# A change to a kernel

A Trainium2 kernel in Tile for eight cores. Each change is traced through the code before it is run; then its result is given, and at the end why.

## The inputs

From the reference program:

~~~python
D_MODEL = 1024
BATCH = 1
SEQ = 512
DEPTH = 1
HEAD_DIM = 64
NSA_HEADS = 6
NSA_KV_HEADS = 2
NSA_GROUP = NSA_HEADS // NSA_KV_HEADS
CMP_BLOCK = 32
CMP_STRIDE = 16
CMP_HIDDEN = 256
SLC_BLOCK = 64
SLC_TOPN = 8
WIN = 512
NSA_QB = 64
FORCE_SCORE = 1e9
DIL_PAIRS = ((128, 1), (512, 4), (2048, 16))
DIL_HPG = 2
DIL_HEADS = DIL_HPG * len(DIL_PAIRS)
DIL_QB = 128
HG_HEADS = 4
HG_DIM = 64
HG_CHUNK = 64
LB_TINY = 1e-30
D_FF = 4 * D_MODEL
PLE_DIM = 256
EPS = 1e-6
NEG = -1e30
NSA_Q_W = NSA_HEADS * HEAD_DIM
NSA_KV_W = NSA_KV_HEADS * HEAD_DIM
DIL_W = DIL_HEADS * HEAD_DIM
HG_W = HG_HEADS * HG_DIM
IN_WIDTHS = (NSA_Q_W,) + (NSA_KV_W,) * 6 + (3 * NSA_HEADS,) + (DIL_W,) * 3 + (HG_W,) * 4
IN_TOTAL = sum(IN_WIDTHS)
MIX_W = NSA_Q_W + DIL_W + HG_W
kernel_name = 'hybrid_nsa_dilated_hgrn2_parallel'
_drawn_inputs = setup_float32
def setup_float32(seed: int = 0) -> dict:
    key = jax.random.key(0)
    ks = jax.random.split(key, 18)
    f32 = jnp.float32
    def nrm(k, shape, fan_in):
        return jax.random.normal(k, shape, f32) * (fan_in ** -0.5)
    def gain(k, shape):
        return 1.0 + 0.05 * jax.random.normal(k, shape, f32)
    return {
        'x': jax.random.normal(ks[0], (BATCH, SEQ, D_MODEL), f32),
        'p': jax.random.normal(ks[1], (DEPTH, BATCH, SEQ, PLE_DIM), f32),
        'w_in': nrm(ks[2], (DEPTH, D_MODEL, IN_TOTAL), D_MODEL),
        'w_out': nrm(ks[3], (DEPTH, MIX_W, D_MODEL), MIX_W),
        'cmp_pos': 0.02 * jax.random.normal(ks[4], (DEPTH, 2, CMP_BLOCK, HEAD_DIM), f32),
        'cmp_w1': nrm(ks[5], (DEPTH, 2, CMP_BLOCK * HEAD_DIM, CMP_HIDDEN), CMP_BLOCK * HEAD_DIM),
        'cmp_w2': nrm(ks[6], (DEPTH, 2, CMP_HIDDEN, HEAD_DIM), CMP_HIDDEN),
        'hg_lb': 0.1 * jax.random.normal(ks[7], (DEPTH, HG_W), f32),
        'g_pre_mix': gain(ks[8], (DEPTH, D_MODEL)),
        'g_post_mix': gain(ks[9], (DEPTH, D_MODEL)),
        'g_pre_mlp': gain(ks[10], (DEPTH, D_MODEL)),
        'g_post_mlp': gain(ks[11], (DEPTH, D_MODEL)),
        'w_up': nrm(ks[12], (DEPTH, D_MODEL, D_FF), D_MODEL),
        'w_down': nrm(ks[13], (DEPTH, D_FF, D_MODEL), D_FF),
        'g_ple': gain(ks[14], (DEPTH, D_MODEL)),
        'w_ple_gate': nrm(ks[15], (DEPTH, D_MODEL, D_MODEL), D_MODEL),
        'w_ple_proj': nrm(ks[16], (DEPTH, PLE_DIM, D_MODEL), PLE_DIM),
    }
def setup_float32(seed=0):
    import zlib
    import numpy as np
    out = dict(_drawn_inputs(seed))
    spreads = {}
    factors = {'cmp_pos': 6.727, 'g_ple': 23.925}
    for name, (base, spread) in spreads.items():
        noise = np.random.default_rng([zlib.crc32(name.encode()), seed]).standard_normal(out[name].shape)
        drawn = base * np.exp(spread * noise) if base else spread * noise
        out[name] = jnp.asarray(drawn.astype(out[name].dtype))
    for name, factor in factors.items():
        out[name] = (out[name] * factor).astype(out[name].dtype)
    return out
def setup_inputs():
    return {k: jnp.asarray(v).astype(jnp.bfloat16) for k, v in setup_float32(0).items()}
~~~

## The kernel

This version passes the check below. Parts that the changes do not touch are left out, as marked.

~~~python
import ml_dtypes
import numpy as np
import concourse.bass as bass
from concourse import mybir
BF = mybir.dt.bfloat16
F32 = mybir.dt.float32
ALU = mybir.AluOpType
ACT = mybir.ActivationFunctionType
AX = mybir.AxisListType
G8 = [list(range(8))]
EPS = 1e-6
BIG = 1e30
NQ, NKC, NKS, NVS, NGATE = 0, 384, 640, 768, 1152
DQ, DK, DV, HQ, HF, HI, HGG = 1170, 1554, 1938, 2322, 2578, 2834, 3090
def input_shard_spec():
    eight = ("core_a", "core_b", "hbm")
    return {
        "p": (None, None, eight, None),
        "w_up": (None, None, eight),
        "w_down": (None, eight, None),
    }
def _tables():
# ... lines 23 to 29 left out
    for hf in range(2):
        t = 256 + 64 * (p // 32) + 32 * hf + p % 32
        d = t[:, None] - np.arange(512)[None, :]
        nsa[hf] = np.where(d >= 0, -d, -BIG)
    small = np.zeros((8, 128, 100), np.float32)
    dil = np.zeros((8, 128, 768), np.float32)
    for c in range(8):
# ... lines 37 to 39 left out
        for h in range(3):
            m = np.where(16 * nn[None, :] + 31 <= t[:, None], -nsl[3 * k + h] * np.abs(t[:, None] - (16 * nn[None, :] + 15.5)), -BIG)
            small[c, :, 31 * h:31 * h + 31] = m
            small[c, :, 96 + h] = nsl[3 * k + h]
# ... lines 44 to 46 left out
        ks = np.arange(512)
        d = t[:, None] - ks[None, :]
        dil[c, :, 0:512] = np.where((d >= 0) & (d <= 128), -dsl[h] * d, -BIG)
        d = t[:, None] - t[None, :]
        dil[c, :, 512:640] = np.where(d >= 0, -dsl[2 + h] * d, -BIG)
        dil[c, :, 640:768] = np.where((d >= 0) & (d % 16 == 0), -dsl[4 + h] * d, -BIG)
    msk = np.zeros((128, 7, 64), np.float32)
    for l in range(7):
        hh = 64 >> l
        ss, tt = p[:, None], p[p % (2 * hh) >= hh][None, :]
        msk[:, l, :] = (ss // (2 * hh) == tt // (2 * hh)) & (ss % (2 * hh) < hh)
    sh = np.zeros((128, 256), np.float32)
# ... lines 59 to 67 left out
def kernel(tc, ins, outs):
    nc = tc.nc
    V, S, P, T = nc.vector, nc.scalar, nc.gpsimd, nc.tensor
    nsa_np, small_np, dil_np, msk_np, sh_np, const_np = _tables()
    t_nsa = nc.inline_tensor(nsa_np, name="t_nsa")
    t_small = nc.inline_tensor(small_np, name="t_small")
    t_dil = nc.inline_tensor(dil_np, name="t_dil")
    t_msk = nc.inline_tensor(msk_np, name="t_msk")
    t_sh = nc.inline_tensor(sh_np, name="t_sh")
    t_const = nc.inline_tensor(const_np, name="t_const")
    pid = nc.partition_id()
    kv = pid // 4
    j4 = pid % 4
    hf = pid % 2
    br = (pid // 2) % 2
    hgn = pid // 2
    with (
        tc.sbuf_pool(name="sb", bufs=1) as sb,
        tc.sbuf_pool(name="wk", bufs=2) as wk,
        tc.psum_pool(name="ps", bufs=1) as psp,
    ):
        S.preload_act_table_set("natural_log_exp_and_others")
        early_cm = tc.sbuf_pool(name="early", bufs=1)
        early = early_cm.__enter__()
        def ps(name, dt=F32, tag="n"):
            return psp.tile([128, 2048 // (4 if dt == F32 else 2)], dt, name=name, tag=tag, bufs={"n": 2, "t": 1, "o": 1, "c": 1, "d": 1, "h": 2}[tag])
        persist = {"const", "wup", "wdn", "eps", "send", "recvt", "gT", "xr", "pph", "gs", "xO", "whg", "wpp", "pT",
                   "wo8", "xp", "zz", "pin", "xo", "wgt", "gl"}
        cur = [early]
        def tl(shape, name, dt=BF):
            return (sb if name in persist else cur[0]).tile(shape, dt, name=name)
        def ld(out, in_, eng=None):
            (eng or nc.sync).dma_start(out=out, in_=in_)
        W = ins["w_in"][0].rearrange("(k p) c -> p k c", p=128)
        x = tl([128, 4, 1024], "x")
        xin = ins["x"][0].rearrange("(t p) d -> p t d", p=128)
        gbc = tl([128, 1024], "gbc")
        const = tl([128, 384], "const")
        gl = tl([56, 128], "gl")
        ld(x[:, 0, :], xin[:, 0, :])
        ld(gbc[:], ins["g_pre_mix"][0:1, :].to_broadcast([128, 1024]), S)
        ld(x[:, 1, :], xin[:, 1, :])
        ld(const[:], t_const[:, :], S)
        ld(x[:, 2, :], xin[:, 2, :])
        ld(x[:, 3, :], xin[:, 3, :], S)
        ident = const[:, 0:128]
        ones1k = const[:, 128:256]
        ones64 = const[:, 256:384]
        small = tl([128, 100], "small", F32)
        wK = tl([128, 8, 256], "wK")
        wV = tl([128, 8, 320], "wV")
        wq = tl([128, 8, 192], "wq")
# ... lines 120 to 128 left out
        dilm = tl([128, 768], "dilm", F32)
        xo = tl([64, 1024], "xo")
        pin = tl([64, 256], "pin")
        whg = tl([128, 8, 256], "whg")
        wo8 = tl([128, 8, 1024], "wo8")
        wup = tl([128, 8, 512], "wup")
        wdn = tl([128, 4, 1024], "wdn")
        wpp = tl([128, 2, 1024], "wpp")
        wgt = tl([128, 8, 1024], "wgt")
        wo = ins["w_out"][0]
        ld(wV[:, :, 0:64], W[:, :, bass.ds(NVS + kv * 64 + br * 256, 64)])
# ... lines 140 to 148 left out
        for gi, nm_ in enumerate(["g_pre_mix", "g_post_mix", "g_pre_mlp", "g_post_mlp", "g_ple"]):
            ld(gl[8 * gi:8 * gi + 8, :], ins[nm_][0].rearrange("(k p) -> k p", p=128), P)
        ld(wg9[:], W[:, :, bass.ds(NGATE + kv * 9, 9)])
        ld(wcmp[:], W[:, :, bass.ds(NKC + kv * 128, 128)])
        ld(w1s[:], ins["cmp_w1"][0][bass.ds(kv, 1), :, bass.ds(j4 * 64, 64)].rearrange("o (l p) c -> p (o l) c", p=128))
        ld(gl[40:56, :], ins["cmp_pos"][0][bass.ds(kv, 1)].rearrange("o (l r) d -> (o l) (r d)", r=2))
        ld(w2s[:], ins["cmp_w2"][0][bass.ds(kv, 1), bass.ds(j4 * 64, 64), :].rearrange("o h d -> (o h) d"))
        ld(shm[:], t_sh[:, :])
# ... lines 157 to 162 left out
        for g in (1, 2):
            ld(wV[:, :, 128 + 64 * g:192 + 64 * g], W[:, :, bass.ds(DV + kv * 64 + 128 * g, 64)])
        ld(xo[:], ins["x"][0][bass.ds(pid * 64, 64), :])
        ld(pin[:], ins["p"][0, 0])
        ld(whg[:], W[:, :, HGG:HGG + 256])
        ld(wo8[:, 0, :], wo[192 * 0:192 * 0 + 128, :])
        ld(wo8[0:64, 2 + 0, :], wo[192 * 0 + 128:192 * 0 + 192, :])
        ld(wo8[64:128, 2 + 0, :], wo[640 + 64 * 0:704 + 64 * 0, :])
        ld(wo8[0:64, 4 + 0, :], wo[384 + 64 * 0:448 + 64 * 0, :])
        ld(wo8[64:128, 4 + 0, :], wo[512 + 64 * 0:576 + 64 * 0, :])
        ld(wo8[:, 6 + 0, :], wo[768 + 128 * 0:896 + 128 * 0, :])
        ld(wpp[:], ins["w_ple_proj"][0].rearrange("(k p) c -> p k c", p=128))
        eps = tl([128, 1], "eps", F32)
# ... lines 176 to 195 left out
        P.memset(vth[:], 0.0)
        zz = tl([128, 512], "zz")
        V.memset(zz[:], 0.0)
        def warm(n, src, tag):
            pw = ps("pw", tag=tag)
            for _ in range(n):
                T.matmul(pw[:], zz[:, 0:128], src, start=True, stop=True)
        warm(18, zz[:], "o")
        ssq = tl([128, 4], "ssq", F32)
        rs0 = tl([128, 4], "rs0", F32)
        xT = tl([128, 8, 512], "xT")
        nm = tl([128, 3, 512], "nm", F32)
        for h in range(3):
            P.tensor_scalar(nm[:, h, :], nsad[:], small[:, 96 + h:97 + h], None, ALU.mult)
        xgs, xns = {}, {}
        def x_s(t):
            junk = wk.tile([128, 1024], BF, name="junk", tag="junk")
            S.activation(junk[:], x[:, t, :], ACT.Square, accum_out=ssq[:, t:t + 1])
            S.activation(rs0[:, t:t + 1], ssq[:, t:t + 1], ACT.Ln, bias=eps[:], scale=1.0 / 1024)
            S.activation(rs0[:, t:t + 1], rs0[:, t:t + 1], ACT.Exp, scale=-0.5)
        def x_g(t):
            xgs[t] = wk.tile([128, 1024], BF, name="xg", tag="xg")
            V.tensor_tensor(xgs[t][:], x[:, t, :], gbc[:], ALU.mult)
        def x_n(t):
            xns[t] = wk.tile([128, 1024], BF, name="xn", tag="xn")
            V.tensor_scalar(xns[t][:], xgs[t][:], rs0[:, t:t + 1], None, ALU.mult)
        def x_t(t):
            pt = ps("pt", BF, "n")
            for k in range(8):
                T.transpose(pt[:, 128 * k:128 * k + 128], xns[t][:, 128 * k:128 * k + 128], ident)
            (S.copy if t == 2 else V.tensor_copy)(xT[:, :, 128 * t:128 * t + 128], pt[:].rearrange("p (k t) -> p k t", k=8))
        vt = tl([128, 4, 192], "vt")
        PV = {}
        def x_v(t):
            if t % 2 == 0:
                PV[0] = ps("pv", tag="d")
            pv = PV[0]
            for k in range(8):
                T.matmul(pv[:, 192 * (t % 2):192 * (t % 2) + 192], xT[:, k, 128 * t:128 * t + 128], wV[:, k, 0:192], start=(k == 0), stop=(k == 7))
            if t % 2 == 1:
                S.copy(vt[:, t - 1:t + 1, :].rearrange("p t f -> p (t f)"), pv[:, 0:384])
        with tc.manual_schedule(engines={mybir.EngineType.Activation, mybir.EngineType.DVE}):
            x_s(0), x_g(0), x_s(1), x_g(1), x_n(0), x_s(2), x_n(1), x_g(2), x_t(0), x_s(3), x_g(3), x_n(2), x_t(1), x_n(3), x_t(2), x_t(3)
        x_v(0), x_v(1), x_v(2), x_v(3)
# ... lines 240 to 251 left out
        P.tensor_copy(xO[:], xT[:, :, bass.ds(pid * 64, 64)])
        gT = tl([128, 56], "gT")
        def gain(i, a=0, b=8):
            return gT[:, 8 * i + a:8 * i + b].unsqueeze(2).to_broadcast([128, b - a, 64])
        def proj(out, w, xx):
            for k in range(8):
                T.matmul(out, w(k), xx(k), start=(k == 0), stop=(k == 7))
        def late_loads():
            P.tensor_copy(wo8[0:1, 1, 0:1], A['kca'][0:1, 0, 0:1])
            P.tensor_copy(wo8[0:1, 3, 0:1], A['kca'][0:1, 0, 0:1])
            P.tensor_copy(wo8[64:65, 3, 0:1], A['kca'][0:1, 0, 0:1])
            P.tensor_copy(wo8[0:1, 5, 0:1], A['kca'][0:1, 0, 0:1])
            P.tensor_copy(wo8[64:65, 5, 0:1], A['kca'][0:1, 0, 0:1])
            P.tensor_copy(wo8[0:1, 7, 0:1], A['kca'][0:1, 0, 0:1])
            ld(wo8[:, 1, :], wo[192 * 1:192 * 1 + 128, :])
            ld(wo8[0:64, 2 + 1, :], wo[192 * 1 + 128:192 * 1 + 192, :])
            ld(wo8[64:128, 2 + 1, :], wo[640 + 64 * 1:704 + 64 * 1, :])
            ld(wo8[0:64, 4 + 1, :], wo[384 + 64 * 1:448 + 64 * 1, :])
            ld(wo8[64:128, 4 + 1, :], wo[512 + 64 * 1:576 + 64 * 1, :])
            ld(wo8[:, 6 + 1, :], wo[768 + 128 * 1:896 + 128 * 1, :])
        A = {}
        def late_up():
            P.tensor_copy(wup[0:1, 0, 0:1], A["kca"][0:1, 0, 0:1])
            ld(wup[:], ins["w_up"][0].rearrange("(k p) c -> p k c", p=128))
        def cmp_a():
            pgl = ps("pgl", BF, "c")
            T.transpose(pgl[:, 0:56], gl[:], ident[0:56, 0:56])
            V.tensor_copy(gT[:], pgl[:, 0:56])
            pc = ps("pc", tag="c")
            proj(pc[:], lambda k: wcmp[:, k, :], lambda k: xT[:, k, :])
            yield
            S.copy(kcs[0:64, 0, :], pc[0:64, :])
            S.copy(kcs[64:128, 0, 0:511], pc[0:64, 1:512])
            S.copy(kcs[0:64, 1, :], pc[64:128, :])
            S.copy(kcs[64:128, 1, 0:511], pc[64:128, 1:512])
            yield
            ph = ps("ph", tag="c")
            for lp in range(16):
                T.matmul(ph[0:64, 62:63], w1s[:, lp, :], gT[:, 40 + lp:41 + lp], start=(lp == 0), stop=(lp == 15))
            for lp in range(16):
                T.matmul(ph[0:64, 0:62].rearrange("p (h n) -> p h n", h=2), w1s[:, lp, :],
# ... lines 293 to 296 left out
            z = tl([64, 62], "z", F32)
            V.tensor_scalar(z[:], ph[0:64, 0:62], pb[:], None, ALU.add)
            ze = tl([64, 62], "ze", F32)
            S.activation(ze[:], z[:], ACT.Exp, scale=-1.0)
            yield
            V.tensor_scalar(ze[:], ze[:], 1e30, 1.0, ALU.min, ALU.add)
            V.reciprocal(ze[:], ze[:])
            hid = tl([64, 62], "hid")
# ... lines 305 to 309 left out
            kca = tl([64, 8, 32], "kca")
            with tc.collective(replica_groups=G8, shared_outs=[kca[:]], sems=1) as cc:
                (recv,) = cc.sems
                cc.remote_dma_broadcast_einops(kca[:], kcp[:], remote_sem=recv, rearrange="R p S f -> S p R f")
# ... lines 314 to 376 left out
        def nsa_gate():
# ... lines 378 to 388 left out
            gv = tl([128, 3], "gv", F32)
            V.tensor_scalar(gv[:], gate[:, 18:27].rearrange("p (h r) -> p h r", r=3)[:, :, 0:1].rearrange("p h r -> p (h r)"), small[:, 93:94], None, ALU.mult)
            A["gv"], A["gsel"] = gv, gsel
        units = [(i, h) for i in range(2) for h in range(3)]
        U = {}
        def nsa_s(u):
# ... lines 395 to 398 left out
            ss = wk.tile([128, 512], F32, name="ss", tag="ss", bufs=3)
            mx = wk.tile([128, 1], F32, name="mx", tag="mx", bufs=6)
            V.tensor_tensor_reduce(ss[:, 0:nk], pS[:, 0:nk], nm[:, h, off:off + nk], 1.0, -3e38, ALU.add, ALU.max, mx[:])
            nmx = wk.tile([128, 1], F32, name="nmx", tag="nmx", bufs=6)
            V.tensor_scalar(nmx[:], mx[:], -1.0, None, ALU.mult)
            pr = wk.tile([128, 512], BF, name="pr", tag="pr", bufs=4)
            den = wk.tile([128, 1], F32, name="den", tag="den", bufs=6)
            S.activation(pr[:, 0:nk], ss[:, 0:nk], ACT.Exp, bias=nmx[:], accum_out=den[:])
            U[u] = (pr, den)
        def nsa_n(u):
            i, h = units[u]
            nk = 256 * (i + 1)
            pr, den = U[u]
            V.reciprocal(den[:], den[:])
            dg = wk.tile([128, 128], BF, name="dg", tag="dg", bufs=3)
            V.tensor_scalar(dg[:], ident, den[:], A["gsel"][:, i, h:h + 1], ALU.mult, ALU.mult)
            U[u] = (pr, dg)
        def nsa_t(u):
            i, h = units[u]
            nk = 256 * (i + 1)
            pr, dg = U[u]
            ptp = ps("ptp", tag="t")
            for kt in range(nk // 128):
                T.matmul(ptp[:, 128 * kt:128 * kt + 128], pr[:, 128 * kt:128 * kt + 128], dg[:], start=True, stop=True)
            prT = wk.tile([128, 512], BF, name="prT", tag="prT", bufs=4)
            S.copy(prT[:, 0:nk], ptp[:, 0:nk])
            U[u] = prT
        def nsa_pv(u):
            i, h = units[u]
            nk = 256 * (i + 1)
            if "oab" not in A:
                A["oab"] = ps("oab", tag="o")
            oab = A["oab"]
            od = oab[64 * h:64 * h + 64, 128 * i:128 * i + 128] if h < 2 else oab[0:64, 256 + 128 * i:384 + 128 * i]
            for kt in range(nk // 128):
                T.matmul(od, vt[:, kt, 0:64], U[u][:, 128 * kt:128 * kt + 128], start=(kt == 0), stop=(kt == nk // 128 - 1))
        def nsa():
# ... lines 436 to 446 left out
            oab = A["oab"]
            S.copy(send[:, :, 0:32], oab[:, 0:256].rearrange("p (s a) -> p s a", a=32))
            V.tensor_copy(send[0:64, :, 32:64], oab[0:64, 256:512].rearrange("p (s a) -> p s a", a=32))
        hk = tl([128, 128], "hk")
# ... lines 451 to 455 left out
        def hg_a():
# ... lines 457 to 461 left out
            for b in range(4):
                S.copy(hq[32 * b:32 * b + 32, :], pf[32:64, 128 * b:128 * b + 128])
            yield
            V.tensor_scalar(sg[:], sg[:], 1e37, 1.0, ALU.min, ALU.add)
            V.reciprocal(sg[:], sg[:])
            S.activation(lf[:], sg[:], ACT.Ln, bias=lnb[:], scale=2.0 ** 50)
            V.tensor_scalar(hk[:], sg[:], -1.0, 1.0, ALU.mult, ALU.add)
            yield
            V.tensor_scalar(lf[:], lf[:], -50.0 * float(np.log(2.0)), None, ALU.add)
            V.tensor_tensor_scan(cs[:], onesf[:], lf[:], 0.0, ALU.mult, ALU.add)
            dd = tl([128, 2, 7, 64], "dd", F32)
            for l in range(7):
# ... lines 474 to 495 left out
            for b in range(4):
                P.tensor_tensor(qc[32 * b:32 * b + 32, b, :], hq[32 * b:32 * b + 32, :], ec[32 * b:32 * b + 32, :], ALU.mult)
            V.tensor_scalar(kk[:, 1, :], kk[:, 0, :], esh[:, 0:1], None, ALU.mult)
            V.tensor_scalar(kk[:, 2, :], kk[:, 0, :], esh[:, 1:2], None, ALU.mult)
            yield
            pkk = ps("pkk", BF, "h")
            for i in range(3):
                T.transpose(pkk[:, 128 * i:128 * i + 128], kk[:, i, :], ident)
            kkT = tl([128, 3, 128], "kkT")
            S.copy(kkT[:].rearrange("p a b -> p (a b)"), pkk[:, 0:384])
            for l in range(7):
                hh = 64 >> l
# ... lines 508 to 514 left out
        def hg_b():
# ... lines 516 to 525 left out
            for b in range(1, 4):
                S.copy(st[32 * b:32 * b + 32, :], pst[32 * b:32 * b + 32, 0:128])
            yield
            for b in range(4):
                r = slice(32 * b, 32 * b + 32)
                pa = ps("pa", tag="h")
                for l in range(7):
# ... lines 533 to 535 left out
                else:
                    pac = wk.tile([128, 448], BF, name="pac", tag="pac")
                    S.copy(pac[:], pa[:, 0:448])
                    (P if b == 1 else V).tensor_tensor(am[:, b, :], pac[:], msk[:], ALU.mult)
                yield
            yield
            poh = ps("poh", tag="h")
            for b in range(4):
# ... lines 544 to 550 left out
                if b < 3:
                    yield
            S.copy(send[:, :, 112:176], poh[:, :].rearrange("p (s a) -> p s a", a=64))
        def dil():
            pdq = ps("pdq", tag="d")
# ... lines 556 to 559 left out
            dq = tl([64, 3, 128], "dq")
            S.mul(dq[:, 0:2, :].rearrange("p a b -> p (a b)"), pdq[0:64, 0:256], 0.125)
            S.mul(dq[:, 2, :], pdq[64:128, 128:256], 0.125)
            dk = tl([64, 2, 128], "dk")
            S.copy(dk[:, 0, :], pdq[0:64, 256:384])
            S.copy(dk[:, 1, :], pdq[64:128, 256:384])
            yield
            sd = tl([128, 768], "sd", F32)
            dm = tl([128, 4], "dm", F32)
            pS0 = ps("pS0", tag="d")
            T.matmul(pS0[:], dq[:, 0, :], k0T[:], start=True, stop=True)
            V.tensor_tensor_reduce(sd[:, 0:512], pS0[:], dilm[:, 0:512], 1.0, -3e38, ALU.add, ALU.max, dm[:, 0:1])
            yield
            pS1 = ps("pS1", tag="d")
# ... lines 574 to 576 left out
            for g, (a, e) in enumerate(segs[1:]):
                V.tensor_tensor_reduce(sd[:, a:e], pS1[:, 128 * g:128 * g + 128], dilm[:, a:e], 1.0, -3e38, ALU.add, ALU.max, dm[:, g + 1:g + 2])
            yield "pdv"
            pdv = ps("pdv", tag="d")
            proj(pdv[:, 0:128], lambda k: xD[:, k, :], lambda k: wV[:, k, 192:320])
            dv = tl([128, 2, 64], "dv")
            S.copy(dv[:].rearrange("p a b -> p (a b)"), pdv[:, 0:128])
            ndm = tl([128, 1], "ndm", F32)
            V.tensor_reduce(ndm[:], dm[:, 0:3], AX.X, ALU.max, negate=True)
            dden = tl([128, 1], "dden", F32)
            dp = tl([128, 768], "dp")
            S.activation(dp[:], sd[:], ACT.Exp, bias=ndm[:], accum_out=dden[:])
            yield
            V.reciprocal(dden[:], dden[:])
            V.tensor_scalar(dp[:], dp[:], dden[:], None, ALU.mult)
            yield
            pdt = ps("pdt", BF, "d")
            for i in range(6):
                T.transpose(pdt[:, 128 * i:128 * i + 128], dp[:, 128 * i:128 * i + 128], ident)
            dpT = tl([128, 768], "dpT")
            S.copy(dpT[:, 0:384], pdt[:, 0:384])
            V.tensor_copy(dpT[:, 384:768], pdt[:, 384:768])
            yield
            pdo = ps("pdo", tag="d")
            for kt in range(4):
                T.matmul(pdo[0:64, 0:128], vt[:, kt, 128:192], dpT[:, 128 * kt:128 * kt + 128], start=(kt == 0), stop=(kt == 3))
            T.matmul(pdo[64:128, 0:128], dv[:, 0, :], dpT[:, 512:640], start=True, stop=True)
            T.matmul(pdo[64:128, 128:256], dv[:, 1, :], dpT[:, 640:768], start=True, stop=True)
            S.copy(send[:, :, 96:112], pdo[:, 0:128].rearrange("p (s a) -> p s a", a=16))
            V.tensor_copy(send[64:128, :, 80:96], pdo[64:128, 128:256].rearrange("p (s a) -> p s a", a=16))
        xr = tl([128, 8, 64], "xr")
        xp = tl([128, 512], "xp", F32)
        pT = tl([128, 2, 64], "pT")
        pph = tl([128, 512], "pph", F32)
        gs = tl([128, 128], "gs", F32)
        def own():
            yield
            pgg = ps("pgg")
            for n in range(2):
                proj(pgg[:, 64 * n:64 * n + 64], lambda k: whg[:, k, 128 * n:128 * n + 128], lambda k: xO[:, k, :])
            S.activation(gs[:], pgg[:, 0:128], ACT.Exp, scale=-1.0)
            V.tensor_scalar(gs[:], gs[:], 1e18, 1.0, ALU.min, ALU.add)
            S.activation(gs[:], gs[:], ACT.Ln)
            S.activation(gs[:], gs[:], ACT.Exp, scale=-1.0)
            V.tensor_tensor(gs[:], gs[:], pgg[:, 0:128], ALU.mult)
            pxo = ps("pxo", BF, "t")
            for k in range(8):
                T.transpose(pxo[:, 64 * k:64 * k + 64], xo[:, 128 * k:128 * k + 128], ident[0:64, 0:64])
            S.copy(xr[:].rearrange("p k t -> p (k t)"), pxo[:, 0:512])
            ppt = ps("ppt", BF, "t")
            for k in range(2):
                T.transpose(ppt[:, 64 * k:64 * k + 64], pin[:, 128 * k:128 * k + 128], ident[0:64, 0:64])
            S.copy(pT[:].rearrange("p k t -> p (k t)"), ppt[:, 0:128])
            ppp = ps("ppp")
            for m in range(8):
                for k in range(2):
                    T.matmul(ppp[:, 64 * m:64 * m + 64], wpp[:, k, 128 * m:128 * m + 128], pT[:, k, :], start=(k == 0), stop=(k == 1))
            S.mul(pph[:], ppp[:], 0.5)
            P.tensor_tensor(xp[:], pph[:], xr[:].rearrange("p k t -> p (k t)"), ALU.add)
        def run(*gens):
            gens = list(gens)
            while gens:
                for g in list(gens):
                    try:
                        next(g)
                    except StopIteration:
                        gens.remove(g)
        def chain(*fs):
            for f in fs:
                yield from f()
        hga, ng, cma = hg_a(), nsa(), cmp_a()
        next(hga)
        run(nsa_q())
        next(ng)
        run(nsa_gate())
        for _ in range(8):
            for g in (cma, hga, ng):
                next(g, None)
        G = {"o": own(), "d": dil(), "h": hg_b(), "c": cmp_b(), "n": ng}
        with tc.manual_schedule(engines={mybir.EngineType.PE}):
            for s in "ddhnnhdnhdnnhhccdnnhhddnnnhdchcchho":
                next(G[s], None)
            run(G["o"])
            warm(4, wpp[:, 0, 0:512], "n")
        for s in G:
            run(G[s])
        recvt = tl([128, 8, 176], "recvt")
        with tc.collective(replica_groups=G8, shared_outs=[recvt[:]], sems=1) as cc:
            (rsem,) = cc.sems
            cc.remote_dma_broadcast_einops(recvt[:], send[:], remote_sem=rsem, rearrange="R p S f -> S p R f")
            cc.wait_inc(rsem, 16, acquire=[recvt[:]])
        early_cm.__exit__(None, None, None)
        late_cm = tc.sbuf_pool(name="late", bufs=1, reuse_waits="tile")
        cur[0] = late_cm.__enter__()
        def gated(dst, src, dep):
            P.tensor_copy(dst[0:1, 0, 0:1], dep)
            ld(dst[:], src)
        gated(wgt, ins["w_ple_gate"][0].rearrange("(k p) c -> p k c", p=128), recvt[0:1, 0, 0:1])
        hs4 = tl([128, 2, 64], "hs4", F32)
        V.tensor_reduce(hs4[:], recvt[:].rearrange("p (q r) f -> p q f r", q=2)[:, :, 112:176, :], AX.X, ALU.add)
        hsq = tl([128, 128], "hsq")
        hsf = hs4[:].rearrange("p n t -> p (n t)")
        S.activation(hsq[:], hsf, ACT.Square)
        rv = recvt[:].rearrange("p (k b h) f -> p k b h f", k=2, b=2)
        oT = tl([128, 2, 2, 32], "oT")
        oX = tl([128, 2, 64], "oX")
        oXn = oX[0:64].rearrange("p k (h a) -> p k h a", h=2)
        for (dst, pr_, c0, c1) in ((oT[:], 128, 0, 64), (oXn, 64, 32, 80)):
            V.tensor_tensor(dst, rv[0:pr_, :, 0, :, c0:c0 + 32], rv[0:pr_, :, 1, :, c0:c0 + 32], ALU.add)
            for k in range(2):
                dk_ = dst[:, k].rearrange("p h (b a) -> p h b a", b=2)
                V.tensor_tensor(dk_, dk_, rv[0:pr_, k, :, :, c1:c1 + 16].rearrange("p b h a -> p h b a"), ALU.add)
        oD = tl([128, 2, 16, 4], "oD")
        dvw = recvt[:].rearrange("p (h j) f -> p h j f", h=2)
        for h in range(2):
            P.tensor_copy(oD[:, h], dvw[:, h, :, 96:112].rearrange("p j a -> p a j"))
            P.tensor_copy(oX[64:128, h, :].rearrange("p (a j) -> p a j", j=4), dvw[64:128, h, :, 80:96].rearrange("p j a -> p a j"))
        phn = ps("phn", tag="c")
        T.matmul(phn[:, 0:128], ones64, hsq[:], start=True, stop=True)
        hr = tl([128, 128], "hr", F32)
        S.activation(hr[:], phn[:, 0:128], ACT.Ln, bias=eps[:])
        S.activation(hr[:], hr[:], ACT.Exp, scale=-0.5)
        V.tensor_tensor(hsf, hsf, gs[:], ALU.mult)
        oH = tl([128, 2, 64], "oH")
        V.tensor_tensor(oH[:].rearrange("p n t -> p (n t)"), hsf, hr[:], ALU.mult)
        for k in range(8):
            V.tensor_scalar(wup[:, k, :], wup[:, k, :], gT[:, 16 + k:17 + k], None, ALU.mult)
        pms = [ps("pm%d" % i) for i in range(2)]
        tiles = [(0, oT[:, 0].rearrange("p h a -> p (h a)")), (1, oT[:, 1].rearrange("p h a -> p (h a)"))]
        tiles += [(2, oX[:, 0, :]), (3, oX[:, 1, :])]
        tiles += [(4, oD[:, 0].rearrange("p a j -> p (a j)")), (5, oD[:, 1].rearrange("p a j -> p (a j)"))]
        tiles += [(6, oH[:, 0, :]), (7, oH[:, 1, :])]
        with tc.manual_schedule(engines={mybir.EngineType.PE}):
            for hv, grp in ((0, range(6)), (1, range(6)), (0, (6, 7)), (1, (6, 7))):
                for i in grp:
                    wi, o = tiles[i]
                    for m in range(4):
                        T.matmul(pms[hv][:, 64 * m:64 * m + 64], wo8[:, wi, 512 * hv + 128 * m:512 * hv + 128 * m + 128], o,
                                 start=(i == 0 and m == 0), stop=(i == 7 and m == 3))
        def v3(ap):
            return ap.rearrange("p (k t) -> p k t", t=64)
        def bc(ap, n=8):
            return ap.unsqueeze(1).to_broadcast([128, n, 64])
        def gb(g, a=0, n=8):
            return g[:, a:a + n].unsqueeze(2).to_broadcast([128, n, 64])
        def small_t(nm_):
            return tl([128, 64], nm_, F32)
        def rsq(dst, src):
            S.activation(dst, src, ACT.Ln, bias=eps[:])
            S.activation(dst, dst, ACT.Exp, scale=-0.5)
        sq1 = tl([128, 512], "n1sq")
        a1 = tl([128, 512], "a1", F32)
        hn = tl([128, 512], "hn")
        hp = tl([128, 512], "hp", F32)
        r1 = small_t("r1")
        CH = ((0, 2), (2, 8))
# ... lines 733 to 736 left out
        for k in range(8):
            T.matmul(pn1[:, 0:64], ones1k, sq1[:, 64 * k:64 * k + 64], start=(k == 0), stop=(k == 7))
        with tc.manual_schedule(engines={mybir.EngineType.DVE}):
            for hv in range(2):
                V.tensor_tensor(v3(a1[:, 256 * hv:256 * hv + 256]), v3(pms[hv][:, 0:256]), gb(gT, 8 + 4 * hv, 4), ALU.mult)
            rsq(r1[:], pn1[:, 0:64])
            with tc.collective(replica_groups=G8, shared_outs=[hnAs[0][:], hnAs[1][:]], sems=2) as cc:
                for q, (k0, k1) in enumerate(CH):
                    c = slice(64 * k0, 64 * k1)
                    V.tensor_tensor(v3(a1[:, c]), v3(a1[:, c]), bc(r1[:], k1 - k0), ALU.mult)
                    V.tensor_tensor(v3(hn[:, c]), v3(a1[:, c]), xr[:, k0:k1, :], ALU.add)
                    cc.remote_dma_broadcast_einops(hnAs[q][:], hn[:, c], remote_sem=cc.sems[q], repeat="R p f -> S p R f")
                for q in range(2):
                    cc.wait_inc(cc.sems[q], 16, acquire=[hnAs[q][:]])
        P.tensor_tensor(hp[:], a1[:], xp[:], ALU.add)
        gated(wdn, ins["w_down"][0].rearrange("(k p) c -> p k c", p=128), hnAs[1][0:1, 0, 0:1])
        h2x = tl([128, 512], "h2x")
        V.tensor_scalar(h2x[:], hn[:], 2.0, None, ALU.mult)
        for k in range(8):
            V.tensor_scalar(wgt[:, k, :], wgt[:, k, :], gT[:, 32 + k:33 + k], None, ALU.mult)
        sq2 = tl([128, 512], "n2sq")
        S.activation(sq2[:], hn[:], ACT.Square)
        ms1, epq = small_t("ms1"), small_t("epq")
        u = tl([128, 4, 512], "u")
        pus = [ps("pu", tag="nnhh"[m]) for m in range(4)]
        with tc.manual_schedule(engines={mybir.EngineType.PE}):
            warm(3, zz[:], "o")
            for q, (k0, k1) in enumerate(CH):
                for m in range(4):
                    for k in range(k0, k1):
                        T.matmul(pus[m][:].rearrange("p (r t) -> p r t", r=8), wup[:, k, 128 * m:128 * m + 128],
                                 hnAs[q][:, :, 64 * (k - k0):64 * (k - k0) + 64], start=(k == 0), stop=(k == 7))
            pn2 = ps("pn", tag="c")
            for k in range(8):
                T.matmul(pn2[:, 0:64], ones1k, sq2[:, 64 * k:64 * k + 64], start=(k == 0), stop=(k == 7))
        V.tensor_scalar(ms1[:], pn2[:, 0:64], EPS, None, ALU.add)
        V.scalar_tensor_tensor(epq[:], ms1[:], EPS, ms1[:], ALU.mult, ALU.mult)
        for m in range(4):
            ru = wk.tile([128, 512], F32, name="ru", tag="ru")
            S.activation(ru[:], pus[m][:], ACT.Relu)
            V.tensor_tensor(u[:, m, :], ru[:], ru[:], ALU.mult)
        p2 = ps("p2")
        p1 = ps("p1")
        pst3 = ps("pst3", tag="c")
        CY = ((0, 5), (5, 8))
        yrs = [tl([128, 8, 64 * (k1 - k0)], "yr%d" % k0) for k0, k1 in CY]
        yss = [tl([128, 8, 64 * (k1 - k0)], "ys%d" % k0) for k0, k1 in CY]
        with tc.collective(replica_groups=G8, shared_outs=[yrs[0][:], yrs[1][:]], sems=2) as cc:
            for q, (k0, k1) in enumerate(CY):
                for m in range(k0, k1):
                    py = ps("py", tag="todtodto"[m])
                    for k in range(4):
                        T.matmul(py[:], wdn[:, k, 128 * m:128 * m + 128], u[:, k, :], start=(k == 0), stop=(k == 3))
                    (S.copy if m % 2 == 1 else V.tensor_copy)(yss[q][:, :, 64 * (m - k0):64 * (m - k0) + 64], py[:].rearrange("p (s t) -> p s t", s=8))
                cc.remote_dma_broadcast_einops(yrs[q][:], yss[q][:], remote_sem=cc.sems[q], rearrange="R p S f -> S p R f")
                cc.wait_inc(cc.sems[q], 16, acquire=[yrs[q][:]])
        y3 = tl([128, 512], "y3")
        sqs = [tl([128, 512], "sq%d" % i) for i in range(3)]
        def p1_mm(ms):
            for m in ms:
                for k in range(8):
                    T.matmul(p1[:, 64 * m:64 * m + 64], wgt[:, k, 128 * m:128 * m + 128], hn[:, 64 * k:64 * k + 64], start=(k == 0), stop=(k == 7))
        def st_mm(q, order):
            k0, k1 = CY[q]
            for i in order:
                for k in range(k0, k1):
                    T.matmul(pst3[:, 64 * i:64 * i + 64], ones1k, sqs[i][:, 64 * k:64 * k + 64],
                             start=(q == 0 and i == order[0] and k == k0), stop=(q == 1 and i == order[-1] and k == k1 - 1))
        def p2_mm(q):
            for k in range(*CY[q]):
                for m in range(8):
                    T.matmul(p2[:, 64 * m:64 * m + 64], wgt[:, k, 128 * m:128 * m + 128], y3[:, 64 * k:64 * k + 64], start=(k == 0 and m == 0), stop=(k == 7 and m == 7))
        with tc.manual_schedule(engines={mybir.EngineType.PE}):
            for q, (k0, k1) in enumerate(CY):
                n = k1 - k0
                c = slice(64 * k0, 64 * k1)
                pys = ps("pys", tag="h")
                for r in range(8):
                    T.matmul(pys[:, 0:64 * n], ident, yrs[q][:, r, :], start=(r == 0), stop=(r == 7))
                V.tensor_tensor(v3(y3[:, c]), v3(pys[:, 0:64 * n]), gb(gT, 24 + k0, n), ALU.mult)
                S.activation(sqs[0][:, c], pys[:, 0:64 * n], ACT.Square)
                V.tensor_tensor(sqs[2][:, c], y3[:, c], h2x[:, c], ALU.mult)
                S.activation(sqs[1][:, c], y3[:, c], ACT.Square)
                if q == 0:
                    p1_mm(range(0, 2))
                    p2_mm(0)
                    st_mm(0, (0, 2, 1))
                else:
                    p1_mm(range(2, 4))
                    st_mm(1, (0, 2, 1))
                    p2_mm(1)
                    p1_mm(range(4, 8))
        r3, e4, r4 = small_t("r3"), small_t("e4"), small_t("r4")
        z = tl([128, 512], "z_", F32)
        th = tl([128, 512], "th", F32)
        yh = tl([128, 512], "yh", F32)
        ob = tl([128, 512], "ob")
        with tc.manual_schedule(engines={mybir.EngineType.DVE}):
            V.tensor_tensor(r3[:], pst3[:, 0:64], epq[:], ALU.add)
            S.activation(r3[:], r3[:], ACT.Ln)
            S.activation(r3[:], r3[:], ACT.Exp, scale=-0.5)
            V.tensor_tensor(e4[:], pst3[:, 64:128], r3[:], ALU.mult)
            V.tensor_tensor(e4[:], e4[:], pst3[:, 128:192], ALU.add)
            V.tensor_tensor(e4[:], e4[:], r3[:], ALU.mult)
            V.tensor_tensor(e4[:], e4[:], ms1[:], ALU.add)
            V.tensor_scalar(e4[:], e4[:], EPS, None, ALU.max)
            S.activation(r4[:], e4[:], ACT.Ln)
            S.activation(r4[:], r4[:], ACT.Exp, scale=-0.5)
            for q in range(2):
                c = slice(256 * q, 256 * q + 256)
                V.tensor_tensor(v3(z[:, c]), v3(p2[:, c]), bc(r3[:], 4), ALU.mult)
                V.tensor_tensor(z[:, c], z[:, c], p1[:, c], ALU.add)
        for q in range(2):
            c = slice(256 * q, 256 * q + 256)
            P.tensor_tensor(v3(yh[:, c]), v3(y3[:, c]), bc(r3[:], 4), ALU.mult)
            P.tensor_tensor(hp[:, c], hp[:, c], yh[:, c], ALU.add)
        oAs = [tl([64, 8, 512], "oA%d" % q) for q in range(2)]
        outv = outs[0][0].rearrange("(r t) d -> t r d", t=64)
        with tc.collective(replica_groups=G8, shared_outs=[oAs[0][:], oAs[1][:]], sems=2) as cc:
            for q in range(2):
                c = slice(256 * q, 256 * q + 256)
                V.tensor_tensor(v3(z[:, c]), v3(z[:, c]), bc(r4[:], 4), ALU.mult)
                S.activation(th[:, c], z[:, c], ACT.Tanh, scale=0.5)
                V.tensor_tensor(th[:, c], th[:, c], pph[:, c], ALU.mult)
                V.tensor_tensor(ob[:, c], th[:, c], hp[:, c], ALU.add)
                pot = ps("pot", BF, "td"[q])
                for m in range(4):
                    T.transpose(pot[0:64, 128 * m:128 * m + 128], ob[:, 256 * q + 64 * m:256 * q + 64 * m + 64], ident)
                of = tl([64, 512], "of%d" % q)
                S.copy(of[:], pot[0:64, 0:512])
                cc.remote_dma_broadcast_einops(oAs[q][:], of[:], remote_sem=cc.sems[q], repeat="R p f -> S p R f")
                cc.wait_inc(cc.sems[q], 16, acquire=[oAs[q][:]])
        for q in range(2):
            nc.sync.dma_start(out=outv[:, :, 512 * q:512 * q + 512], in_=oAs[q][:])
        late_cm.__exit__(None, None, None)
~~~

## The check

Each version is built for the chip and then run in the instruction-level simulator with its race detector on. The run must end, and the outputs must be finite and agree with the reference within bounds. A version can fail by a data race, a semaphore race, a deadlock, NaN or inf, wrong values, a read of memory that it has not written, or a refusal by the build. The simulator fills memory that was never written with NaN and refuses most reads of bytes that still belong to an earlier tile. Tile gives a tile its slot at its first write; tiles of one tag take their slots in the order in which the code first writes them, while other ready work may be reordered; a deadlock over slots is found when the kernel is built. The race detector takes semaphore waits and drains, with what follows from them, as order. Queue order serves between TensorE's matmuls and transposes, except in the row-tile case below; on another engine it does not order a compute instruction's write after an earlier compute instruction's read, whatever the distance. It also counts as data races, when nothing orders them, two engines on one PSUM bank and 32-partition quadrant, reads included; two matmuls from different row tiles of one tiling mode into one bank and quadrant; and two Pool instructions in which different Q7 cores both read or both write the same 16 partitions, the cores being counted from each operand's start partition. A wait on an engine's compute instruction covers its earlier compute instructions. Most reads of SBUF or PSUM bytes last written under another tensor's name are refused, padding included.

## Change 1, to the kernel above

~~~diff
--- before.py
+++ after.py
@@ -92,7 +92,7 @@
         def ps(name, dt=F32, tag="n"):
             return psp.tile([128, 2048 // (4 if dt == F32 else 2)], dt, name=name, tag=tag, bufs={"n": 2, "t": 1, "o": 1, "c": 1, "d": 1, "h": 2}[tag])
         persist = {"const", "wup", "wdn", "eps", "send", "recvt", "gT", "xr", "pph", "gs", "xO", "whg", "wpp", "pT",
-                   "wo8", "xp", "zz", "pin", "xo", "wgt", "gl"}
+                   "wo8", "xp", "gf", "zz", "pin", "xo", "wgt", "gl"}
         cur = [early]
         def tl(shape, name, dt=BF):
             return (sb if name in persist else cur[0]).tile(shape, dt, name=name)
@@ -606,6 +606,8 @@
             V.tensor_copy(send[64:128, :, 80:96], pdo[64:128, 128:256].rearrange("p (s a) -> p s a", a=16))
         xr = tl([128, 8, 64], "xr")
         xp = tl([128, 512], "xp", F32)
+        gf = tl([128, 8], "gf", F32)
+        P.tensor_copy(gf[:], gT[:, 16:24])
         pT = tl([128, 2, 64], "pT")
         pph = tl([128, 512], "pph", F32)
         gs = tl([128, 128], "gs", F32)
@@ -623,6 +625,8 @@
             for k in range(8):
                 T.transpose(pxo[:, 64 * k:64 * k + 64], xo[:, 128 * k:128 * k + 128], ident[0:64, 0:64])
             S.copy(xr[:].rearrange("p k t -> p (k t)"), pxo[:, 0:512])
+            for k in range(5):
+                V.tensor_scalar(wup[:, k, :], wup[:, k, :], gT[:, 16 + k:17 + k], None, ALU.mult)
             ppt = ps("ppt", BF, "t")
             for k in range(2):
                 T.transpose(ppt[:, 64 * k:64 * k + 64], pin[:, 128 * k:128 * k + 128], ident[0:64, 0:64])
@@ -699,8 +703,8 @@
         V.tensor_tensor(hsf, hsf, gs[:], ALU.mult)
         oH = tl([128, 2, 64], "oH")
         V.tensor_tensor(oH[:].rearrange("p n t -> p (n t)"), hsf, hr[:], ALU.mult)
-        for k in range(8):
-            V.tensor_scalar(wup[:, k, :], wup[:, k, :], gT[:, 16 + k:17 + k], None, ALU.mult)
+        for k in range(5, 8):
+            S.mul(wup[:, k, :], wup[:, k, :], gf[:, k:k + 1])
         pms = [ps("pm%d" % i) for i in range(2)]
         tiles = [(0, oT[:, 0].rearrange("p h a -> p (h a)")), (1, oT[:, 1].rearrange("p h a -> p (h a)"))]
         tiles += [(2, oX[:, 0, :]), (3, oX[:, 1, :])]
@@ -776,7 +780,6 @@
             S.activation(ru[:], pus[m][:], ACT.Relu)
             V.tensor_tensor(u[:, m, :], ru[:], ru[:], ALU.mult)
         p2 = ps("p2")
-        p1 = ps("p1")
         pst3 = ps("pst3", tag="c")
         CY = ((0, 5), (5, 8))
         yrs = [tl([128, 8, 64 * (k1 - k0)], "yr%d" % k0) for k0, k1 in CY]
@@ -790,12 +793,13 @@
                     (S.copy if m % 2 == 1 else V.tensor_copy)(yss[q][:, :, 64 * (m - k0):64 * (m - k0) + 64], py[:].rearrange("p (s t) -> p s t", s=8))
                 cc.remote_dma_broadcast_einops(yrs[q][:], yss[q][:], remote_sem=cc.sems[q], rearrange="R p S f -> S p R f")
                 cc.wait_inc(cc.sems[q], 16, acquire=[yrs[q][:]])
+        p1s = [ps("p1%d" % i, tag="no"[i]) for i in range(2)]
         y3 = tl([128, 512], "y3")
         sqs = [tl([128, 512], "sq%d" % i) for i in range(3)]
         def p1_mm(ms):
             for m in ms:
                 for k in range(8):
-                    T.matmul(p1[:, 64 * m:64 * m + 64], wgt[:, k, 128 * m:128 * m + 128], hn[:, 64 * k:64 * k + 64], start=(k == 0), stop=(k == 7))
+                    T.matmul(p1s[m // 4][:, 64 * (m % 4):64 * (m % 4) + 64], wgt[:, k, 128 * m:128 * m + 128], hn[:, 64 * k:64 * k + 64], start=(k == 0), stop=(k == 7))
         def st_mm(q, order):
             k0, k1 = CY[q]
             for i in order:
@@ -831,10 +835,21 @@
         th = tl([128, 512], "th", F32)
         yh = tl([128, 512], "yh", F32)
         ob = tl([128, 512], "ob")
-        with tc.manual_schedule(engines={mybir.EngineType.DVE}):
+        pc1 = tl([128, 256], "pc1", F32)
+        pc2 = tl([128, 256], "pc2", F32)
+        S.copy(pc1[:], p1s[0][:, 0:256])
+        with tc.manual_schedule(engines={mybir.EngineType.DVE, mybir.EngineType.Pool, mybir.EngineType.Activation}):
             V.tensor_tensor(r3[:], pst3[:, 0:64], epq[:], ALU.add)
             S.activation(r3[:], r3[:], ACT.Ln)
             S.activation(r3[:], r3[:], ACT.Exp, scale=-0.5)
+            S.copy(pc2[:], p2[:, 0:256])
+            for q in range(2):
+                c = slice(256 * q, 256 * q + 256)
+                P.tensor_tensor(v3(yh[:, c]), v3(y3[:, c]), bc(r3[:], 4), ALU.mult)
+                if q == 0:
+                    P.tensor_tensor(v3(z[:, 0:256]), v3(pc2[:]), bc(r3[:], 4), ALU.mult)
+                    P.tensor_tensor(z[:, 0:256], z[:, 0:256], pc1[:], ALU.add)
+                P.tensor_tensor(hp[:, c], hp[:, c], yh[:, c], ALU.add)
             V.tensor_tensor(e4[:], pst3[:, 64:128], r3[:], ALU.mult)
             V.tensor_tensor(e4[:], e4[:], pst3[:, 128:192], ALU.add)
             V.tensor_tensor(e4[:], e4[:], r3[:], ALU.mult)
@@ -842,20 +857,18 @@
             V.tensor_scalar(e4[:], e4[:], EPS, None, ALU.max)
             S.activation(r4[:], e4[:], ACT.Ln)
             S.activation(r4[:], r4[:], ACT.Exp, scale=-0.5)
+            for q in (1,):
+                c = slice(256 * q, 256 * q + 256)
+                V.tensor_tensor(v3(z[:, c]), v3(p2[:, c]), bc(r3[:], 4), ALU.mult)
+                V.tensor_tensor(z[:, c], z[:, c], p1s[q][:, 0:256], ALU.add)
             for q in range(2):
                 c = slice(256 * q, 256 * q + 256)
-                V.tensor_tensor(v3(z[:, c]), v3(p2[:, c]), bc(r3[:], 4), ALU.mult)
-                V.tensor_tensor(z[:, c], z[:, c], p1[:, c], ALU.add)
-        for q in range(2):
-            c = slice(256 * q, 256 * q + 256)
-            P.tensor_tensor(v3(yh[:, c]), v3(y3[:, c]), bc(r3[:], 4), ALU.mult)
-            P.tensor_tensor(hp[:, c], hp[:, c], yh[:, c], ALU.add)
+                V.tensor_tensor(v3(z[:, c]), v3(z[:, c]), bc(r4[:], 4), ALU.mult)
         oAs = [tl([64, 8, 512], "oA%d" % q) for q in range(2)]
         outv = outs[0][0].rearrange("(r t) d -> t r d", t=64)
         with tc.collective(replica_groups=G8, shared_outs=[oAs[0][:], oAs[1][:]], sems=2) as cc:
             for q in range(2):
                 c = slice(256 * q, 256 * q + 256)
-                V.tensor_tensor(v3(z[:, c]), v3(z[:, c]), bc(r4[:], 4), ALU.mult)
                 S.activation(th[:, c], z[:, c], ACT.Tanh, scale=0.5)
                 V.tensor_tensor(th[:, c], th[:, c], pph[:, c], ALU.mult)
                 V.tensor_tensor(ob[:, c], th[:, c], hp[:, c], ALU.add)
~~~

### Trace

1. The hunks, in order.
 - `persist` gains `"gf"`, so that tile comes from pool `sb`.
 - After `def dil()`, `gf` [128, 8] F32 is made and `P.tensor_copy(gf[:], gT[:, 16:24])` is issued: SBUF, Pool.
 - In `own()`, five in-place DVE scalings of `wup` slabs 0 to 4 by `gT` columns 16 to 20 are added.
 - After `oH`, the DVE loop over eight slabs becomes an ScalarE loop over slabs 5 to 7, scaled by `gf[:, k:k + 1]`.
 - `p1 = ps("p1")` (tag n) is removed. After the y exchange, `p1s` takes tags n and o, and `p1_mm` writes `p1s[m // 4]`, columns `64 * (m % 4)`.
 - `pc1` and `pc2` ([128, 256] F32) are added. ScalarE copies PSUM into them, and Pool does the first half of `z`.
 - The manual schedule now covers DVE, Pool and Activation. The `z` by `r4` multiply moves out of the output collective.

2. The `gf` copy. Who writes `gT` before it? `gT = tl([128, 56], "gT")` only names the tile. The printed writer is `V.tensor_copy(gT[:], pgl[:, 0:56])`, inside `def cmp_a()`. Since `cmp_a` contains `yield`, it is a generator function: defining it runs nothing, and calling it runs nothing until `next`. The call is `hga, ng, cma = hg_a(), nsa(), cmp_a()`, which stands after `def chain`, hence after `def own`, hence after the `gf` copy.

3. Tracing execution by hand. At the `gf` line, the Python executed so far is the loads, the `x_s` to `x_v` work, the `xO` copy, `gT = tl(...)`, some definitions and the `hk` setup. The generators have not been created. Later, `next(hga)`, `run(nsa_q())`, `next(ng)` and `run(nsa_gate())` go first. On the first trip of `for _ in range(8)`, `next(cma)` runs `T.transpose(pgl...)` and then the write of `gT`. That is the first printed write, and it follows the `gf` copy in program order.

4. Is the copy perhaps inside a function body? Its indentation in the diff equals that of `xp = tl([128, 512], "xp", F32)`, which sits at the level of `def dil()`. It is therefore plain top-level code of the kernel body and runs once, immediately. A nested position would have saved it; it is not nested.

5. Could dependency tracking delay the copy until `gT` is filled? Tile derives a read-after-write edge from an earlier traced write. Here the write is traced later, so the only possible edge is write-after-read, which holds the DVE write behind the Pool read. That fixes the wrong order instead of curing it. Moreover a tile gets its slot at its first write, so at this read `gT` has no contents of its own and perhaps no slot.

6. Could an unseen line write `gT` earlier? The gaps at top level between the tile call and the copy include the lines just after `hk`; their text is not shown. The printed writer fills all 56 columns from the transpose of `gl`, which leaves no need for another writer. Nothing printed closes the question in favour of the copy.

7. The `own()` scalings. Is `gT` written by then? The scheduled string advances "o" only last, and `cma` has started long before, so yes. Is `wup` loaded? Its load stands in `late_up`, whose call lies in omitted lines, but `own` is traced at the end of the PE schedule. If the call comes in `cmp_b`, whose turns "c" precede "o", the order is right; the call itself is not visible. The DVE forms are the removed ones moved up, with a one-column scalar starting at partition 0.

8. The ScalarE scalings. `S.mul(wup[:, k, :], wup[:, k, :], gf[:, k:k + 1])` uses a [128, 1] scale in SBUF; the Trainium skill's ScalarE page allows scale as a per-partition pointer operand. Slabs 5, 6, 7 are disjoint from 0 to 4, so each is scaled once. The columns match: `gf` column 5 is `gT` column 21. These factors are the ones from step 2, so three of eight slabs depend on them.

9. `p1s`. Tag n has two slots. `p2` and `p1s[0]` take them, as `p2` and `p1` did, and `p1s[0]` is written first at `p1_mm(range(0, 2))`, then `p2`. Tag o: `"todtodto"` gives o to m = 1, 4 and 7; `p1s[1]` is first written at m = 4, after m = 7 has been evacuated by ScalarE for `yss[1]`, on which `pys` of q = 1 depends. No cycle. Indices: m = 3 goes to tile 0 columns 192 to 255, m = 7 to tile 1 columns 192 to 255; each group ends before the next `start`.

10. The tail. Pool reads `pc1`, `pc2`, `r3`, `y3`, `hp`: all SBUF, so the no-PSUM rule is kept. `S.copy(pc2[:], p2[:, 0:256])` and the DVE read of `p2[:, 256:512]` share a bank, but both name one tile, and Tile serialises same-bank pairs of two engines within a tensor. ScalarE order is Ln, Exp, `pc2`, Ln, Exp; DVE produces `e4` before waiting on Pool's `z`, so the queues do not wait in a ring. The `r4` multiply of half 0 follows Pool's writes by tracked dependency. Operands all start at partition 0, so each Q7 core keeps its own partitions.

11. Weighing. The tail and PSUM hunks close on the lines quoted. The `gf` copy does not: it reads `gT[:, 16:24]` before the code's only printed write, on every schedule, since program order fixes it. It is met early, before `hg_a` starts, and before any use of the NaN that would come from it. The forecast is a refused read of never-written memory, whether reported when tracing the tile or by the simulator; a NaN through slabs 5 to 7 is the second possibility.

Verdict before the run: it reads memory that it has not written, or goes out of bounds (chance of passing: 4 in 100).

### Result

The version read memory that it had not written, or went out of bounds.

~~~text
concourse.bass_interp.WorkerFailure: Worker process crashed during simulation: 1 (exit code 1), 2 (exit code 1), 3 (exit code 1), 4 (exit code 1), 5 (exit code 1), 6 (exit code 1), 7 (exit code 1), 8 (exit code 1)
Worker 1 raised RuntimeError: Attempt to read data for sbuf tensor gT_357 (id: 65) accessed memory that's uninitialized
(The other workers' errors are in this exception's `raised`, and on stderr.)
~~~

## Trying a fix

Steps 2 to 5 found it. The uninitialized `gT_357` is the tile `gT`, which `P.tensor_copy(gf[:], gT[:, 16:24])` reads before `cmp_a` writes it. A repair must issue the copy after that write; `own()` is advanced late enough and already reads `gT`.

~~~diff
--- before.py
+++ after.py
@@ -608,5 +608,4 @@
         xp = tl([128, 512], "xp", F32)
         gf = tl([128, 8], "gf", F32)
-        P.tensor_copy(gf[:], gT[:, 16:24])
         pT = tl([128, 2, 64], "pT")
         pph = tl([128, 512], "pph", F32)
@@ -626,4 +625,5 @@
                 T.transpose(pxo[:, 64 * k:64 * k + 64], xo[:, 128 * k:128 * k + 128], ident[0:64, 0:64])
             S.copy(xr[:].rearrange("p k t -> p (k t)"), pxo[:, 0:512])
+            P.tensor_copy(gf[:], gT[:, 16:24])
             for k in range(5):
                 V.tensor_scalar(wup[:, k, :], wup[:, k, :], gT[:, 16 + k:17 + k], None, ALU.mult)
~~~

The copy now follows the write of `gT` and precedes the three `S.mul` reads of `gf`, so both get tracked dependencies. No tile or space is added. The run stopped early, so later parts of the change are untested: the `wup` scalings in `own()` need the load of `late_up`, whose call is not printed but likely comes earlier, and the three-engine tail may hide a fault. Both look ordered on the printed lines. Chance of passing: 83 in 100.

The patched version passed the check.

The pass confirms that `gT` is written before the moved copy reads it. The forecast's placing of `late_up`'s call rested on left-out lines. The patch cures the fault (it was not run on a chip) and gives up only the copy's early place in program order, which could not serve. By the printed order, another place is directly after `V.tensor_copy(gT[:], pgl[:, 0:56])` in `cmp_a` (not run). No run tested the change's other hunks alone.

## Why change 1 failed

A copy takes what its source holds at the copy's place in program order, and a read-after-write dependency arises only from a write issued earlier. The refusal of never-written memory comes from the check's description. Before the change, the multiplies after `oH` read these columns straight from `gT`, after the generators had been run to their ends.

On a chip the Pool copy would take whatever bytes lie there, and `S.mul(wup[:, k, :], wup[:, k, :], gf[:, k:k + 1])` would scale slabs 5 to 7 by them, so wrong results are to be expected (not run).

The trace in hindsight. The trace's forecast was right. Steps 2 and 3 decided it.

Step 9 holds when recounted: m = 7 lies in the second chunk, (5, 8), so `pys` of q = 1 depends on its evacuation, and `p1s[0]` is first written at `p1_mm(range(0, 2))`, before `p2`.

Step 6 left top-level gaps open; the message settles that no hidden line had filled the bytes read. Step 7's placing of the `late_up` call rests on left-out lines. The patched version passed with the scalings in `own()` kept, so the run showed no fault there.

To carry over. When a read of a tile is added, find the write that fills the bytes it reads and, if that write stands in a generator function, the `next` that actually runs it, and check that the read is issued after that point.
